# A change to a kernel

A Trainium2 kernel in raw Bass. Each change is traced through the code before it is run; then its result is given, and at the end why.

## The inputs

From the reference program:

~~~python
D_MODEL = 1024
BATCH = 1
SEQ = 1024
DEPTH = 2
GRID_W = 64
HEAD_DIM = D_MODEL // 16
GROUP_W = 4 * HEAD_DIM
MIX_WIDTH = 4 * GROUP_W
N_HEADS_A = 4
N_KV_A = 2
GQA_GROUP = N_HEADS_A // N_KV_A
N_HEADS_B = 4
MLA_Q_RANK = 3 * HEAD_DIM
MLA_KV_RANK = 2 * HEAD_DIM
MLA_NOPE = HEAD_DIM
MLA_ROPE = HEAD_DIM // 2
MLA_V = HEAD_DIM
N_HEADS_C = 4
DIFF_QK = HEAD_DIM // 2
DIFF_V = HEAD_DIM
N_HEADS_D = 4
NA_ROWS_MAX = 8
NA_COLS = 16
D_FF = 4 * D_MODEL
Q_BLOCK = 128
ROPE_BASE = 10000.0
EPS = 1e-6
A_COLS = (N_HEADS_A + 2 * N_KV_A) * HEAD_DIM
B_COLS = MLA_Q_RANK + MLA_KV_RANK + MLA_ROPE
C_COLS = 3 * GROUP_W
D_COLS = 3 * GROUP_W
IN_COLS = A_COLS + B_COLS + C_COLS + D_COLS
SPLITS = (A_COLS, A_COLS + B_COLS, A_COLS + B_COLS + C_COLS)
kernel_name = 'hybrid_parallel_heads_encoder'
_drawn_inputs = setup_inputs
def setup_inputs(seed: int = 0) -> dict:
    key = jax.random.key(seed)
    ks = jax.random.split(key, 26)
    L = DEPTH
    def dense(k, fan_in, fan_out):
        return jax.random.normal(k, (L, fan_in, fan_out), jnp.float32) * fan_in ** -0.5
    def gain(k, dim):
        return 1.0 + 0.02 * jax.random.normal(k, (L, dim), jnp.float32)
    def small(k, shape, sc):
        return sc * jax.random.normal(k, shape, jnp.float32)
    return {
        'x': jax.random.normal(ks[0], (BATCH, SEQ, D_MODEL), jnp.float32),
        'norm_mix_pre': gain(ks[1], D_MODEL),
        'norm_mix_post': gain(ks[2], D_MODEL),
        'norm_mlp_pre': gain(ks[3], D_MODEL),
        'norm_mlp_post': gain(ks[4], D_MODEL),
        'w_in': dense(ks[5], D_MODEL, IN_COLS),
        'a_q_norm': gain(ks[6], HEAD_DIM),
        'a_k_norm': gain(ks[7], HEAD_DIM),
        'b_cq_norm': gain(ks[8], MLA_Q_RANK),
        'b_ckv_norm': gain(ks[9], MLA_KV_RANK),
        'b_w_uq': dense(ks[10], MLA_Q_RANK, N_HEADS_B * (MLA_NOPE + MLA_ROPE)),
        'b_w_ukv': dense(ks[11], MLA_KV_RANK, N_HEADS_B * (MLA_NOPE + MLA_V)),
        'c_lambda_q1': small(ks[12], (L, DIFF_QK), 0.1),
        'c_lambda_k1': small(ks[13], (L, DIFF_QK), 0.1),
        'c_lambda_q2': small(ks[14], (L, DIFF_QK), 0.1),
        'c_lambda_k2': small(ks[15], (L, DIFF_QK), 0.1),
        'd_rel_bias': small(ks[16], (L, N_HEADS_D, 2 * NA_ROWS_MAX - 1, 2 * NA_COLS - 1), 0.1),
        'g_out_a': gain(ks[17], GROUP_W),
        'g_out_b': gain(ks[18], GROUP_W),
        'g_out_c': gain(ks[19], DIFF_V),
        'g_out_d': gain(ks[20], GROUP_W),
        'w_out': dense(ks[21], MIX_WIDTH, D_MODEL),
        'w_up': dense(ks[22], D_MODEL, D_FF),
        'w_down': dense(ks[23], D_FF, D_MODEL),
    }
def setup_inputs(seed=0):
    import zlib
    import numpy as np
    out = dict(_drawn_inputs(seed))
    spreads = {}
    factors = {'norm_mix_post': 2.98,
     'norm_mlp_pre': 3.546,
     'norm_mlp_post': 3.646,
     'a_q_norm': 7.639,
     'a_k_norm': 7.103,
     'b_cq_norm': 8.0,
     'b_ckv_norm': 3.879,
     'c_lambda_q2': 3.657,
     'c_lambda_k2': 2.975,
     'g_out_a': 5.992,
     'g_out_b': 6.314,
     'g_out_c': 8.0,
     'g_out_d': 6.119}
    for name, (base, spread) in spreads.items():
        noise = np.random.default_rng([zlib.crc32(name.encode()), seed]).standard_normal(out[name].shape)
        drawn = base * np.exp(spread * noise) if base else spread * noise
        out[name] = __import__('jax').numpy.asarray(drawn.astype(out[name].dtype))
    for name, factor in factors.items():
        out[name] = (out[name] * factor).astype(out[name].dtype)
    return out
~~~

## The kernel

This version passes the check below. Parts that the changes do not touch are left out, as marked.

~~~python
from contextlib import ExitStack
import itertools
import math
import numpy as np
import concourse.bass as bass
from concourse import mybir
ALU = mybir.AluOpType
ACT = mybir.ActivationFunctionType
AX_X = mybir.AxisListType.X
F32 = mybir.dt.float32
F32R = mybir.dt.float32r
P = 128
SEQ, D, DEPTH = 1024, 1024, 2
NT = SEQ // P
KT = D // P
HALF = 512
HD = 64
GRID_W = 64
NHEAD = 4
B_Q, B_KV, B_ROPE = 3 * HD, 2 * HD, HD // 2
# ... lines 21 to 25 left out
NA_R, NA_C = 8, 16
REL_C = 2 * NA_C - 1
REL_R = 2 * NA_R - 1
REL_N = NHEAD * REL_R * REL_C
EPS = 1e-6
NEG = -1e30
MIN_START = 3.0e38
REL_PAD = 256
REL_ROW = REL_N + 2 * REL_PAD
GRID_H = SEQ // GRID_W
STRIP = P // GRID_H
REL_SPAN = REL_ROW + REL_C * GRID_H
SLOPES = [2.0 ** (-8.0 * (h + 1) / NHEAD) for h in range(NHEAD)]
def shape_constants():
    n = np.arange(SEQ)
    row, col = n % P // STRIP, n // P * STRIP + n % STRIP
# ... lines 42 to 50 left out
    cb, sb = both(angles(t, B_ROPE))
# ... lines 52 to 54 left out
    step = m // P * STRIP + m % STRIP - p % STRIP
    seen = (rows >= first) & (rows < first + NA_R) & (step - STRIP >= -(NA_C // 2)) & (step - STRIP < NA_C // 2)
    li = [0.8 - 0.6 * math.exp(-0.3 * l) for l in range(DEPTH)]
    tables = {
# ... lines 59 to 84 left out
        self.nc, self.base = nc, base
        self.spans = [[int(lo * 1024), int(hi * 1024)] for lo, hi in spans]
    def take(self, name, shape, dt=F32):
        size = 4 * math.prod(shape[1:])
        for span in self.spans:
            if span[1] - span[0] >= size:
                at, span[0] = span[0], span[0] + -(-size // 32) * 32
                return self.nc.alloc_sbuf_tensor_at(name, shape, dt, offset=self.base + at)
        raise ValueError(f"no room for {name}")
def build(nc, a, out):
    with ExitStack() as ctx:
        S = Sems(ctx, nc)
        x_copied = ctx.enter_context(nc.semaphore("x_copied"))
        rel_copied = ctx.enter_context(nc.semaphore("rel_copied"))
        names = itertools.count()
        def sb(c, name, shape, dt=F32):
            return c.enter_context(nc.sbuf_tensor(name, shape, dt))
        def ps(c, name, shape, dt=F32):
            return c.enter_context(nc.psum_tensor(f"{name}{next(names)}", shape, dt))
        def end_stage():
            S.next_stage()
        def clear_last(pool):
            pool.sem_clear(S.range_of(1 - S.now))
        ident = sb(ctx, "ident", [P, P])
        fold = sb(ctx, "fold", [P, HD])
        eps_col = sb(ctx, "eps_col", [P, 1])
        h_hi = sb(ctx, "h_hi", [P, KT, SEQ], F32R)
        h_lo = sb(ctx, "h_lo", [P, KT, SEQ], F32R)
        SB_END = 224 * 1024 - 32
        BASE = -(-(SB_END - nc.sbuf_bytes_remaining) // 32) * 32
        TOP = (SB_END - BASE) / 1024
        def arena(*spans):
            return Arena(nc, BASE, *spans)
        rel_scratch = nc.dram_tensor("rel_scratch", (DEPTH, REL_ROW), F32).ap()
        rel_rows = nc.dram_tensor("rel_rows", (DEPTH, P, REL_SPAN), F32).ap()
        cd_qk = nc.dram_tensor("cd_qk", (8, 2, P, SEQ), F32R).ap()
        cd_v = nc.dram_tensor("cd_v", (NT, P, 2 * NHEAD, P), F32R).ap()
# ... lines 122 to 153 stand in the diff
                nc.tensor.matmul(o, w_hi, x_hi[:, tok], start=first, stop=False)
                nc.tensor.matmul(o, w_hi, x_lo[:, tok], start=False, stop=False)
# ... lines 156 to 161 left out
        def transposes(pe, dst, src_of, n=8):
            for i in range(n):
                last = nc.tensor.transpose(dst[:, i * P:(i + 1) * P], src_of(i), ident[:, :])
            return last
        def strip(x, t):
            return bass.AP(x.tensor, t * STRIP * D, [[GRID_W * D, GRID_H], [D, STRIP], [1, D]])
        def row_vector(src):
            return src.partition_broadcast(P)
        def root(act, ss, width):
            return nc.scalar.activation(ss, ss, ACT.Sqrt, scale=1.0 / width, bias=eps_col[:, 0:1])
        def rstd(dve, ss, step):
            nc.vector.reciprocal(ss, ss).then_inc(S["dve_step"], 1)
            dve.wait_ge(S["dve_step"], step + 1)
            return step + 1
        def by_feature(t):
            return t.rearrange("p (k n) -> p k n", k=KT)
        ROWS_FIRST = 6
        rows_first = arena((92, 104)).take("w_row_first", [P, ROWS_FIRST, HALF])
        def first_rows(sp, layer):
# ... lines 181 to 256 stand in the diff
            w_rows = (P, HD, P)
            with ExitStack() as c, nc.Block() as block:
# ... lines 259 to 275 left out
                src = arena((104, 128))
                b_h = src.take("b_src_h", [P, 3, SEQ], F32R)
                b_l = src.take("b_src_l", [P, 3, SEQ], F32R)
                at = arena((104, 128))
                gc_q = at.take("cos_q", [P, NT, HD])
                gs_q = at.take("sin_q", [P, NT, HD])
# ... lines 282 to 288 left out
                g_a = at.take("a_gain", [P, 2, HD])
# ... lines 290 to 297 left out
                cos_b = bt.take("cos_b", [P, NT, B_ROPE])
                sin_b = bt.take("sin_b", [P, NT, B_ROPE])
                g_b = bt.take("b_gain", [P, B_Q + B_KV])
                b_t1 = bt.take("b_t1", [P, B_ROPE])
                b_t2 = bt.take("b_t2", [P, B_ROPE])
                xb = bt.take("b_xn", [P, 2, 3 * P])
                cs = arena((134, 142)).take("cos_sin", [P, 2, SEQ])
                small = arena((142, TOP))
                b_st = small.take("b_st", [P, 2, NT])
# ... lines 307 to 312 stand in the diff
                row_dst = ((w1_h, w1_l), (w2_h, w2_l), (w1_h, w1_l))
# ... lines 314 to 319 stand in the diff
                    return u_ps[:, 2 * (u % 2):2 * (u % 2) + 2, :].rearrange("p a n -> p (a n)")
                def tokens(t):
                    return slice(t % NT * P, (t % NT + 1) * P)
                def head_values(g):
                    return B["v_s"][:, :, 4 * g:4 * g + 4, :].rearrange("p e t d -> p t e d")
                def value_products(g):
                    src = unit_out(g)
                    return src.rearrange("p (t e d) -> p t e d", t=4, e=NHEAD)
                @block.sync
                def _(sp):
                    def row(r):
                        if r >= ROWS_FIRST + 2:
                            sp.wait_ge(S["row_lo"], r - 1)
                        for d0, c0, n in row_cols[r // KT]:
                            sp.dma_start(row_raw[:, r % 2, d0:d0 + n], w[r % KT * P:(r % KT + 1) * P, c0:c0 + n]) \
                                .then_inc(S[f"row_landed{r % 2}"], 16)
# ... lines 336 to 344 left out
                        sp.dma_start(cd_v[t].bitcast(F32), vt[:, t % 2].bitcast(F32)).then_inc(S[f"v_spilled{t % 2}"], 16)
                    def spill_unit(u):
# ... lines 347 to 367 stand in the diff
                        nope = bw_raw[0:rows, k, 0:2, :].rearrange("p u (h d) -> p (u h) d", h=2)
                        rope = bw_raw[0:rows, k, 2, :].rearrange("p (e d) -> p e d", e=NHEAD)
                        swap = bw_raw[0:rows, k, 3, :].rearrange("p (e d) -> p e d", e=NHEAD)
                        sp.dma_start(nope, q_rows[:, :, 0:HD]).then_inc(S["copy_landed"], 16)
                        sp.dma_start(rope, q_rows[:, :, HD:QK]).then_inc(S["copy_landed"], 16)
                        sp.dma_start(swap[:, :, 0:half], q_rows[:, :, HD + half:QK]).then_inc(S["copy_landed"], 16)
                        sp.dma_start(swap[:, :, half:B_ROPE], q_rows[:, :, HD:HD + half]).then_inc(S["copy_landed"], 16)
                    for j in range(2):
                        sp.dma_start(bw_raw[:, 2, 2 * j:2 * j + 2, :].rearrange("p u (h d) -> p (u h) d", h=2),
                                     wkv[:, :, j * HD:(j + 1) * HD]).then_inc(S["copy_landed"], 16)
# ... lines 378 to 387 left out
                    for j in range(2):
                        for e in range(NHEAD):
                            sp.dma_start(cs[e * B_ROPE:(e + 1) * B_ROPE, j, :],
                                         a["cos_sin_b"][j * B_ROPE:(j + 1) * B_ROPE, :]).then_inc(S["table_landed"], 16)
# ... lines 392 to 401 left out
                    for e in range(NHEAD):
                        for dst, part in ((B["q_h"], rope_h), (B["q_l"], rope_l)):
                            sp.dma_start(dst[R0:R1, e, :].bitcast(F32), part[e * B_ROPE:(e + 1) * B_ROPE, :].bitcast(F32)) \
                                .then_inc(S["stack_landed"], 16)
                    for j in range(2):
                        sp.wait_ge(S[f"spilled{j}"], 2 * 16 * 4)
# ... lines 408 to 414 stand in the diff
                        pool.wait_ge(S["row_hi"], r + 1)
                        nc.gpsimd.tensor_tensor(lo[:, r % KT, :], row_source(r), hi[:, r % KT, :],
                                                ALU.subtract).then_inc(S["row_lo"], 1)
                    def unit_weight_low(u):
# ... lines 419 to 424 stand in the diff
                    unit_weight_low(1)
                    for k, rows in enumerate(w_rows):
                        pool.wait_ge(S["bw_hi"], k + 1)
                        nc.gpsimd.tensor_tensor(bw_l[0:rows, k, :, :], bw_raw[0:rows, k, :, :],
                                                bw_h[0:rows, k, :, :], ALU.subtract).then_inc(S["bw_lo"], 1)
                    for u in range(2, 8):
                        unit_weight_low(u)
                @block.tensor
                def _(pe):
                    def row_product(i, k):
                        hi, lo = row_dst[i // NT]
                        n = row_width[i // NT]
                        for x, wt in ((h_hi, hi), (h_hi, lo), (h_lo, hi)):
                            last = nc.tensor.matmul(u_ps[:, i % 4, 0:n], x[:, k, tokens(i)], wt[:, k, :],
                                                    start=(k == 0 and x is h_hi and wt is hi),
                                                    stop=(k == KT - 1 and x is h_lo))
                        if k == KT - 1:
                            last.then_inc(S["row_done"], 1)
                    def turn_back(j):
                        if j >= 2:
                            pe.wait_ge(S["back_lo"], j - 1)
                        if j < NT:
                            pe.wait_ge(S["res_done"], j + 1)
                            transposes(pe, t_ps[:, j % 2, :], lambda h: res[:, j % 2, h].rearrange("p a d -> p (a d)"), 6) \
                                .then_inc(S["back_done"], 1)
                        else:
# ... lines 451 to 461 stand in the diff
                            pe.wait_ge(S["row_taken"], i - 3)
                        for k in range(KT):
                            row_product(i, k)
                        if i - 2 < 2 * NT:
                            turn_back(i - 2)
# ... lines 467 to 482 left out
                    for u in range(8):
                        if u == 6:
# ... lines 485 to 487 left out
                            query_unit(3, t_ps[:, 1, :]).then_inc(S["rope_gemm"], 1)
# ... lines 489 to 491 left out
                        else:
                            pe.wait_ge(S["lo_done"], u - 1)
# ... lines 494 to 497 left out
                    for j in range(2):
                        pe.wait_ge(S["lo_done"], 7 + j)
                        key_unit(j, unit_out(j)).then_inc(S["kv_gemm"], 1)
                    pe.wait_ge(S["rope_done"], 1)
                    for j in range(2):
                        query_unit(j, t_ps[:, j, :]).then_inc(S["q_gemm"], 1)
# ... lines 504 to 507 left out
                def _(act):
                    def row_high(r):
# ... lines 510 to 515 stand in the diff
                            .then_inc(S["row_hi"], 1)
                    def a_square(t):
                        act.wait_ge(S["row_done"], t + 1)
                        if t >= 2:
                            act.wait_ge(S["sum_done"], t - 1)
                        nc.scalar.activation(sq[:, t % 2, :], u_ps[:, t % 4, 0:6 * HD], ACT.Square) \
                            .then_inc(S["square_done"], 1)
                        nc.scalar.activation(A["v_s"][:, :, t, 0:HD],
                                             u_ps[:, t % 4, 6 * HD:NA].rearrange("p (k d) -> p k d", k=2), ACT.Copy) \
                            .then_inc(S["a_v_hi"], 1)
                    def a_root(t):
                        act.wait_ge(S["sum_done"], t + 1)
                        root(act, ss[:, t % 2, :], HD).then_inc(S["root_done"], 1)
                    def back_high(j):
# ... lines 530 to 535 stand in the diff
                                                 ACT.Copy, scale=HD ** -0.5)
                            nc.scalar.activation(A["k_s"][:, :, tokens(j)],
                                                 t_ps[:, j % 2, HALF:6 * P].rearrange("p (h n) -> p h n", h=2),
                                                 ACT.Copy).then_inc(S["back_hi"], 1)
                        else:
                            nc.scalar.activation(b_h[:, :, tokens(j)],
                                                 t_ps[:, j % 2, 0:3 * P].rearrange("p (h n) -> p h n", h=3),
                                                 ACT.Copy).then_inc(S["back_hi"], 1)
                    def b_square(t):
# ... lines 545 to 547 left out
                        nc.scalar.activation(b_junk[:, B_Q:], x[:, B_Q:B_Q + B_KV], ACT.Square,
                                             accum_out=b_st[:, 1, t:t + 1]).then_inc(S["b_sq"], 1)
                        act.wait_ge(S["b_sq"], t + 1)
                        root(act, b_st[:, 0, t:t + 1], B_Q)
                        root(act, b_st[:, 1, t:t + 1], B_KV).then_inc(S["b_root"], 1)
# ... lines 553 to 563 left out
                    def unit_weight_high(u):
# ... lines 565 to 567 left out
                        nc.scalar.activation(u_h[:, u % 2], u_raw[:, u % 2], ACT.Copy).then_inc(S["w_hi"], 1)
                    def unit_high(u):
# ... lines 570 to 573 left out
                        nc.scalar.activation(st_h[:, u % 2, :], unit_out(u), ACT.Copy, scale=scale) \
                            .then_inc(S["hi_done"], 1)
                    def rope_high():
                        act.wait_ge(S["rope_done"], 1)
                        nc.scalar.activation(rope_h[:, :], roped[:, :], ACT.Copy).then_inc(S["rope_hi"], 1)
# ... lines 579 to 583 left out
                    def key_high(e):
                        act.wait_ge(S["kv_gemm"], e // 2 + 1)
                        nc.scalar.activation(B["k_h"][0:HD, e, :], unit_out(e // 2)[e % 2 * HD:(e % 2 + 1) * HD], ACT.Copy) \
                            .then_inc(S["k_hi"], 1)
                    def head_values_high(g):
# ... lines 589 to 603 stand in the diff
                        b_square(t)
                        if t < 4:
                            row_high(2 * KT + 2 * t)
                            row_high(2 * KT + 2 * t + 1)
                        back_high(NT + t - 2)
                    for t in range(NT):
# ... lines 610 to 614 left out
                        if t == 3:
                            act.wait_ge(S["copy_landed"], 16 * 10)
# ... lines 617 to 637 left out
                def _(dve):
                    step = [0]
                    def after(ins):
                        step[0] += 1
                        ins.then_inc(S["dve_step"], 1)
                        dve.wait_ge(S["dve_step"], step[0])
# ... lines 644 to 646 left out
                    def tables():
# ... lines 648 to 657 left out
                    def a_sums(t):
                        dve.wait_ge(S["square_done"], t + 1)
                        if t >= 2:
                            dve.wait_ge(S["row_taken"], t - 1)
                        nc.vector.tensor_reduce(ss[:, t % 2, :], sq[:, t % 2, :].rearrange("p (h d) -> p h d", d=HD),
                                                AX_X, ALU.add).then_inc(S["sum_done"], 1)
                    def a_norm(t):
# ... lines 665 to 731 left out
                    def unit_low(u):
                        dve.wait_ge(S["hi_done"], u + 1)
                        if u % 2:
                            ins = nc.vector.tensor_tensor(st_l[:, u % 2, :], unit_out(u), st_h[:, u % 2, :], ALU.subtract)
                        else:
                            scale = c_scale[:, u // 2:u // 2 + 1] if u < 4 else -HD ** -0.5
                            ins = nc.vector.scalar_tensor_tensor(out=st_l[:, u % 2, :], in0=unit_out(u), scalar=scale,
                                                                 in1=st_h[:, u % 2, :], op0=ALU.mult, op1=ALU.subtract)
                        ins.then_inc(S["lo_done"], 1)
                    def rope():
                        dve.wait_ge(S["table_landed"], 16 * 2 * NHEAD)
# ... lines 743 to 759 left out
                    def key_low(e):
                        dve.wait_ge(S["k_hi"], e + 1)
                        nc.vector.tensor_tensor(B["k_l"][0:HD, e, :], unit_out(e // 2)[e % 2 * HD:(e % 2 + 1) * HD],
                                                B["k_h"][0:HD, e, :], ALU.subtract).then_inc(S["k_lo"], 1)
                    def head_values_low(g):
# ... lines 765 to 777 stand in the diff
                        back_low(NT + t - 2)
                    for t in range(NT):
# ... lines 780 to 798 left out
        def attention_stage(tag, mem, maps, tiles, mix_cols, mix, fetch=None, values_landed=0, pool_work=None):
# ... lines 800 to 811 left out
            with ExitStack() as c, nc.Block() as block:
# ... lines 813 to 819 left out
                t_ps = ps(c, f"t_ps_{tag}", [P, 2, HALF])
# ... lines 821 to 824 left out
                    def _(sp):
                        fetch(sp)
                @block.gpsimd
                def _(pool):
                    clear_last(pool)
                    if pool_work is not None:
                        pool_work(pool)
# ... lines 832 to 942 left out
                    def after(ins):
                        step[0] += 1
                        ins.then_inc(S["dve_step"], 1)
                        dve.wait_ge(S["dve_step"], step[0])
# ... lines 947 to 1004 left out
                def _(sp):
                    fetch(sp)
# ... lines 1007 to 1128 left out
                    def after(ins):
                        step[0] += 1
                        ins.then_inc(S["dve_step"], 1)
                        dve.wait_ge(S["dve_step"], step[0])
# ... lines 1133 to 1176 left out
        def window_stage(mem, maps, tiles, mix_cols, mix, fetch, values_landed):
# ... lines 1178 to 1189 left out
            with ExitStack() as c, nc.Block() as block:
# ... lines 1191 to 1201 left out
                def _(pool):
                    clear_last(pool)
                @block.sync
                def _(sp):
                    fetch(sp)
# ... lines 1207 to 1302 left out
                def _(dve):
                    step = [0]
                    def after(ins):
                        step[0] += 1
                        ins.then_inc(S["dve_step"], 1)
                        dve.wait_ge(S["dve_step"], step[0])
                    def maximum(n):
# ... lines 1310 to 1313 left out
                        nc.vector.tensor_tensor_reduce(out=s, in0=s, in1=bias(m), scale=1.0, scalar=MIN_START,
                                                       op0=ALU.add, op1=ALU.min,
                                                       accum_out=nmax[:, n:n + 1]).then_inc(S["max_done"], 1)
# ... lines 1317 to 1329 left out
                    for n in range(n_all + 4):
                        if n + 3 < n_all:
                            maximum(n + 3)
                        if n < n_all:
                            low(n)
# ... lines 1335 to 1341 stand in the diff
                v = a[name][layer:layer + 1, :]
                return v if lo is None else v[:, lo:hi]
            mix = arena((48, 80)).take("mix", [P, NT, D])
            am = arena((0, 48))
            A = {"q_h": am.take("a_q_h", [P, 4, SEQ], F32R), "q_l": am.take("a_q_l", [P, 4, SEQ], F32R),
                 "k_s": am.take("a_k_s", [P, 2, SEQ], F32R), "v_s": am.take("a_v_s", [P, 2, NT, P], F32R)}
            B = {"q_h": h_hi[:, 0:NHEAD, :], "k_h": h_hi[:, NHEAD:2 * NHEAD, :],
# ... lines 1349 to 1364 left out
            inner = bm.take("bias_inner", [P, NHEAD, 3 * P])
            seen = bm.take("seen", [P, 3 * P])
            wo_raw = arena((104, 136)).take("wo_raw", [P, KT, D])
            oc = arena((136, 137))
            g_col = oc.take("o_g_col", [P, KT])
# ... lines 1370 to 1376 stand in the diff
            SUMS_IN_A = 17
            wd = a["w_down"][layer]
            def sum_blocks(j):
                raw = mix[:, 2 * (j % 2):2 * (j % 2) + 2, HALF:D].rearrange("p a (h n) -> p a h n", h=2)
                dst = mix[:, 4 + 2 * (j % 2):6 + 2 * (j % 2), HALF:D].rearrange("p a (h n) -> p a h n", h=2)
# ... lines 1382 to 1455 left out
            def fetch_d(sp):
# ... lines 1457 to 1459 left out
                for h in range(NHEAD):
                    for s in range(3):
                        at = REL_PAD + h * REL_R * REL_C + (NA_R - 1) * REL_C + NA_C - 1 + (s - 1) * STRIP
                        src = bass.AP(rel_rows.tensor, layer * (P * REL_SPAN) + at,
# ... lines 1464 to 1543 left out
                h_ps = ps(c, "h_ps", [P, D])
# ... lines 1545 to 1551 left out
                def _(pool):
                    clear_last(pool)
# ... lines 1554 to 1685 left out
                    def after(ins):
                        step[0] += 1
                        ins.then_inc(S["dve_step"], 1)
                        dve.wait_ge(S["dve_step"], step[0])
# ... lines 1690 to 1853 left out
                def _(pool):
                    clear_last(pool)
# ... lines 1856 to 1968 left out
                        transposes(pe, turned(s), lambda k: tile_of(s)[:, k * P:(k + 1) * P]).then_inc(S["tr_done"], 1)
# ... lines 1970 to 2112 left out
                    def after(ins):
                        step[0] += 1
                        ins.then_inc(S["dve_step"], 1)
                        dve.wait_ge(S["dve_step"], step[0])
# ... lines 2117 to 2294 left out
~~~

## The check

Each version is built for the chip and then run in the instruction-level simulator with its race detector on. The run must end, and the outputs must be finite and agree with the reference within bounds. A version can fail by a data race, a semaphore race, a deadlock, NaN or inf, wrong values, a read of memory that it has not written, or a refusal by the build. The simulator fills memory that was never written with NaN and refuses most reads of bytes that still belong to an earlier tile.

## Change 1, to the kernel above

~~~diff
--- before.py
+++ after.py
@@ -122,32 +122,6 @@
         NPAIR = FF // (2 * P)
         act_blocks = nc.dram_tensor("act_blocks", (7, NPAIR, P, HALF), F32).ap()
         down_sums = nc.dram_tensor("down_sums", (4, NPAIR, P, HALF), F32).ap()
-        with ExitStack() as c, nc.Block() as block:
-            zero = sb(c, "zero", [DEPTH, REL_PAD])
-            @block.scalar
-            def _(act):
-                act.wait_ge(S["const_landed"], 1)
-                for at in (0, REL_PAD + REL_N):
-                    act.dma_start(rel_scratch[:, at:at + REL_PAD], zero[:, :]).then_inc(S["copy_landed"], 16)
-                act.dma_start(rel_scratch[:, REL_PAD:REL_PAD + REL_N], a["d_rel_bias"]).then_inc(S["copy_landed"], 16)
-                act.wait_ge(S["copy_landed"], 48)
-            @block.vector
-            def _(dve):
-                nc.vector.memset(zero[:, :], 0.0).then_inc(S["const_landed"], 1)
-                nc.vector.memset(eps_col[:, :], EPS)
-            @block.gpsimd
-            def _(pool):
-                nc.gpsimd.memset(ident[:, :], 0.0).then_inc(S["pool_step"], 1)
-                nc.gpsimd.memset(fold[:, :], 0.0).then_inc(S["pool_step"], 1)
-                pool.wait_ge(S["pool_step"], 2)
-                nc.gpsimd.affine_select(out=ident[:, :], in_=ident[:, :], compare_op=ALU.not_equal, fill=1.0,
-                                        base=0, pattern=[[-1, P]], channel_multiplier=1)
-                nc.gpsimd.affine_select(out=fold[:, :], in_=fold[:, :], compare_op=ALU.not_equal, fill=1.0,
-                                        base=0, pattern=[[-1, HD]], channel_multiplier=1).then_inc(S["pool_step"], 1)
-                pool.wait_ge(S["pool_step"], 3)
-                nc.gpsimd.affine_select(out=fold[:, :], in_=fold[:, :], compare_op=ALU.not_equal, fill=1.0,
-                                        base=-HD, pattern=[[-1, HD]], channel_multiplier=1)
-        end_stage()
         def part_products(dst, w_hi, w_lo, x_hi, x_lo, first, last):
             for n in range(2):
                 o, tok = dst[:, n * HALF:(n + 1) * HALF], slice(n * HALF, (n + 1) * HALF)
@@ -181,76 +155,7 @@
             for r in range(ROWS_FIRST):
                 sp.dma_start(rows_first[:, r, :], a["w_in"][layer][r * P:(r + 1) * P, 0:HALF]) \
                     .then_inc(S["row_landed0"], 16)
-        def first_norm():
-            with ExitStack() as c, nc.Block() as block:
-                fm = arena((0, 48))
-                x = fm.take("x_first", [P, NT, D])
-                junk = fm.take("junk_first", [P, D])
-                gain = fm.take("gain_first", [P, D])
-                hn = fm.take("hn_first", [P, 2, D])
-                stat = arena((48, 80)).take("stat_first", [P, NT])
-                h_ps = ps(c, "h_ps_first", [P, 2, D])
-                @block.gpsimd
-                def _(pool):
-                    clear_last(pool)
-                @block.sync
-                def _(sp):
-                    for t in range(NT):
-                        sp.dma_start(x[:, t, :], strip(a["x"], t)).then_inc(S[f"x_landed{t}"], 16)
-                        if t == 0:
-                            sp.dma_start(gain[:, :], row_vector(a["norm_mix_pre"][0:1, :])) \
-                                .then_inc(S["gain_landed"], 16)
-                    first_rows(sp, 0)
-                    for l in range(DEPTH):
-                        dst = bass.AP(rel_rows.tensor, l * P * REL_SPAN,
-                                      [[STRIP * REL_SPAN + REL_C, GRID_H], [REL_SPAN + 1, STRIP], [1, REL_ROW]])
-                        src = bass.AP(rel_scratch.tensor, l * REL_ROW, [[0, GRID_H], [0, STRIP], [1, REL_ROW]])
-                        sp.dma_start(dst, src).then_inc(rel_copied, 16)
-                    for t in range(NT):
-                        sp.wait_ge(S[f"x_landed{t}"], 16)
-                        sp.dma_start(strip(out, t), x[:, t, :]).then_inc(x_copied, 16)
-                    sp.wait_ge(S["row_landed0"], 16 * ROWS_FIRST)
-                @block.tensor
-                def _(pe):
-                    for t in range(NT):
-                        pe.wait_ge(S["norm_done"], t + 1)
-                        if t >= 2:
-                            pe.wait_ge(S["lo_done"], t - 1)
-                        transposes(pe, h_ps[:, t % 2, :], lambda k, t=t: hn[:, t % 2, k * P:(k + 1) * P]) \
-                            .then_inc(S["tr_done"], 1)
-                @block.scalar
-                def _(act):
-                    for t in range(NT + 1):
-                        if t < NT:
-                            act.wait_ge(S[f"x_landed{t}"], 16)
-                            nc.scalar.activation(junk[:, :], x[:, t, :], ACT.Square,
-                                                 accum_out=stat[:, t:t + 1]).then_inc(S["square_done"], 1)
-                            act.wait_ge(S["square_done"], t + 1)
-                            root(act, stat[:, t:t + 1], D).then_inc(S["root_done"], 1)
-                        if t >= 1:
-                            act.wait_ge(S["tr_done"], t)
-                            nc.scalar.activation(h_hi[:, :, (t - 1) * P:t * P], by_feature(h_ps[:, (t - 1) % 2, :]),
-                                                 ACT.Copy).then_inc(S["hi_done"], 1)
-                @block.vector
-                def _(dve):
-                    step = 0
-                    dve.wait_ge(S["gain_landed"], 16)
-                    for t in range(NT + 1):
-                        if t < NT:
-                            dve.wait_ge(S["root_done"], t + 1)
-                            step = rstd(dve, stat[:, t:t + 1], step)
-                            if t >= 2:
-                                dve.wait_ge(S["tr_done"], t - 1)
-                            nc.vector.scalar_tensor_tensor(out=hn[:, t % 2, :], in0=x[:, t, :],
-                                                           scalar=stat[:, t:t + 1], in1=gain[:, :],
-                                                           op0=ALU.mult, op1=ALU.mult).then_inc(S["norm_done"], 1)
-                        if t >= 1:
-                            dve.wait_ge(S["hi_done"], t)
-                            nc.vector.tensor_tensor(h_lo[:, :, (t - 1) * P:t * P], by_feature(h_ps[:, (t - 1) % 2, :]),
-                                                    h_hi[:, :, (t - 1) * P:t * P], ALU.subtract) \
-                                .then_inc(S["lo_done"], 1)
-            end_stage()
-        def projection_stage(w, vec, wq, wkv, A, B):
+        def projection_stage(w, vec, wq, wkv, A, B, opening):
             q4, half = HD // 4, B_ROPE // 2
             NA, NB, QK = 8 * HD, B_Q + B_KV + B_ROPE, HD + B_ROPE
             R0, R1 = HD, HD + B_ROPE
@@ -307,6 +212,14 @@
                 c_scale = small.take("c_scale", [P, 2])
                 u_ps = ps(c, "u_ps_p", [P, 4, HALF])
                 t_ps = ps(c, "t_ps_p", [P, 2, SEQ])
+                if opening:
+                    fm = arena((0, 40))
+                    x = fm.take("x_first", [P, NT, D])
+                    junk = fm.take("junk_first", [P, D])
+                    gain = fm.take("gain_first", [P, D])
+                    hn = arena((134, 142)).take("hn_first", [P, 2, D])
+                    stat = small.take("stat_first", [P, NT])
+                    zero = arena((132, 133)).take("zero", [DEPTH, REL_PAD])
                 row_cols = [[(0, 0, NA)], [(0, B0, NB)],
                             [(0, C0 + 8 * HD, 4 * HD), (4 * HD, D0 + 8 * HD, 4 * HD)]]
                 row_width = (NA, NB, HALF)
@@ -314,6 +227,9 @@
                 unit_col = [base + j * 4 * HD + pair * P for base in (C0, D0) for pair in range(2) for j in range(2)]
                 def row_landed(r):
                     return 16 * ((r - ROWS_FIRST) // 2 + 1) if r < 16 else 80 + 32 * ((r - 16) // 2 + 1)
+                def first_row_landed(act, r):
+                    if opening and r < ROWS_FIRST:
+                        act.wait_ge(S[f"first_row_landed{r // 2}"], 32)
                 def row_source(r):
                     return rows_first[:, r, :] if r < ROWS_FIRST else row_raw[:, r % 2, 0:row_width[r // KT]]
                 def unit_out(u):
@@ -347,21 +263,61 @@
                         sp.wait_ge(S["lo_done"], u + 1)
                         for j, part in enumerate((st_h, st_l)):
                             sp.dma_start(cd_qk[u, j].bitcast(F32), part[:, u % 2, :].bitcast(F32)).then_inc(S[f"spilled{u % 2}"], 16)
-                    for dst, name in ((gc_q, "cos_a"), (gs_q, "sin_a")):
-                        sp.dma_start(dst[:, :, :], a[name].rearrange("(t p) d -> p t d", p=P)) \
-                            .then_inc(S["const_landed"], 16)
-                    for j, name in enumerate(("a_q_norm", "a_k_norm")):
-                        sp.dma_start(g_a[:, j, :], row_vector(vec(name))).then_inc(S["const_landed"], 16)
-                    for r in range(ROWS_FIRST, KT):
-                        row(r)
-                    for dst, name in ((cos_b, "cos_b"), (sin_b, "sin_b")):
-                        sp.dma_start(dst[:, :, :], a[name].rearrange("(t p) d -> p t d", p=P)) \
-                            .then_inc(S["gain_landed"], 16)
-                    sp.dma_start(g_b[:, 0:B_Q], row_vector(vec("b_cq_norm"))).then_inc(S["gain_landed"], 16)
-                    sp.dma_start(g_b[:, B_Q:], row_vector(vec("b_ckv_norm"))).then_inc(S["gain_landed"], 16)
-                    sp.dma_start(c_scale[:, :], a["c_scale"]).then_inc(S["gain_landed"], 16)
-                    for r in range(KT, 3 * KT):
-                        row(r)
+                    def a_tables():
+                        for dst, name in ((gc_q, "cos_a"), (gs_q, "sin_a")):
+                            sp.dma_start(dst[:, :, :], a[name].rearrange("(t p) d -> p t d", p=P)) \
+                                .then_inc(S["const_landed"], 16)
+                        for j, name in enumerate(("a_q_norm", "a_k_norm")):
+                            sp.dma_start(g_a[:, j, :], row_vector(vec(name))).then_inc(S["const_landed"], 16)
+                    def b_tables():
+                        for dst, name in ((cos_b, "cos_b"), (sin_b, "sin_b")):
+                            sp.dma_start(dst[:, :, :], a[name].rearrange("(t p) d -> p t d", p=P)) \
+                                .then_inc(S["gain_landed"], 16)
+                        sp.dma_start(g_b[:, 0:B_Q], row_vector(vec("b_cq_norm"))).then_inc(S["gain_landed"], 16)
+                        sp.dma_start(g_b[:, B_Q:], row_vector(vec("b_ckv_norm"))).then_inc(S["gain_landed"], 16)
+                        sp.dma_start(c_scale[:, :], a["c_scale"]).then_inc(S["gain_landed"], 16)
+                    def load_x():
+                        for t in range(NT):
+                            sp.dma_start(x[:, t, :], strip(a["x"], t)).then_inc(S[f"x_landed{t}"], 16)
+                            if t == 0:
+                                sp.dma_start(gain[:, :], row_vector(a["norm_mix_pre"][0:1, :])) \
+                                    .then_inc(S["first_gain_landed"], 16)
+                    def copy_x():
+                        for t in range(NT):
+                            sp.wait_ge(S[f"x_landed{t}"], 16)
+                            sp.dma_start(strip(out, t), x[:, t, :]).then_inc(x_copied, 16)
+                    def spread_biases():
+                        sp.wait_ge(S["zero_set"], 1)
+                        for lo in (0, REL_PAD + REL_N):
+                            sp.dma_start(rel_scratch[:, lo:lo + REL_PAD], zero[:, :]).then_inc(S["rel_landed"], 16)
+                        sp.dma_start(rel_scratch[:, REL_PAD:REL_PAD + REL_N], a["d_rel_bias"]) \
+                            .then_inc(S["rel_landed"], 16)
+                        sp.wait_ge(S["rel_landed"], 48)
+                        for l in range(DEPTH):
+                            dst = bass.AP(rel_rows.tensor, l * P * REL_SPAN,
+                                          [[STRIP * REL_SPAN + REL_C, GRID_H], [REL_SPAN + 1, STRIP], [1, REL_ROW]])
+                            src = bass.AP(rel_scratch.tensor, l * REL_ROW, [[0, GRID_H], [0, STRIP], [1, REL_ROW]])
+                            sp.dma_start(dst, src).then_inc(rel_copied, 16)
+                    if opening:
+                        load_x()
+                        for r in range(ROWS_FIRST, KT):
+                            row(r)
+                        a_tables()
+                        copy_x()
+                        for r in range(KT, 2 * KT):
+                            row(r)
+                        sp.wait_ge(S["x_turned"], NT)
+                        b_tables()
+                        spread_biases()
+                        for r in range(2 * KT, 3 * KT):
+                            row(r)
+                    else:
+                        a_tables()
+                        for r in range(ROWS_FIRST, KT):
+                            row(r)
+                        b_tables()
+                        for r in range(KT, 3 * KT):
+                            row(r)
                     sp.wait_ge(S["row_lo"], 3 * KT)
                     for k, rows in enumerate(w_rows[0:2]):
                         q_rows = wq[k * P:k * P + rows]
@@ -408,7 +364,21 @@
                     sp.wait_ge(S["stack_landed"], 16 * (2 + 2 * NHEAD))
                 @block.gpsimd
                 def _(pool):
-                    clear_last(pool)
+                    if not opening:
+                        clear_last(pool)
+                    def set_constants():
+                        nc.gpsimd.memset(ident[:, :], 0.0).then_inc(S["pool_step"], 1)
+                        nc.gpsimd.memset(fold[:, :], 0.0).then_inc(S["pool_step"], 1)
+                        pool.wait_ge(S["pool_step"], 2)
+                        nc.gpsimd.affine_select(out=ident[:, :], in_=ident[:, :], compare_op=ALU.not_equal, fill=1.0,
+                                                base=0, pattern=[[-1, P]], channel_multiplier=1) \
+                            .then_inc(S["ident_set"], 1)
+                        nc.gpsimd.affine_select(out=fold[:, :], in_=fold[:, :], compare_op=ALU.not_equal, fill=1.0,
+                                                base=0, pattern=[[-1, HD]], channel_multiplier=1) \
+                            .then_inc(S["pool_step"], 1)
+                        pool.wait_ge(S["pool_step"], 3)
+                        nc.gpsimd.affine_select(out=fold[:, :], in_=fold[:, :], compare_op=ALU.not_equal, fill=1.0,
+                                                base=-HD, pattern=[[-1, HD]], channel_multiplier=1)
                     def row_low(r):
                         hi, lo = row_dst[r // KT]
                         n = row_width[r // KT]
@@ -419,6 +389,8 @@
                         pool.wait_ge(S["w_hi"], u + 1)
                         nc.gpsimd.tensor_tensor(u_l[:, u % 2], u_raw[:, u % 2], u_h[:, u % 2], ALU.subtract) \
                             .then_inc(S["w_lo"], 1)
+                    if opening:
+                        set_constants()
                     for r in range(3 * KT):
                         row_low(r)
                     unit_weight_low(0)
@@ -451,11 +423,35 @@
                             pe.wait_ge(S["b_res"], j - NT + 1)
                             transposes(pe, t_ps[:, j % 2, :], lambda k: xb[:, j % 2, k * P:(k + 1) * P], 3) \
                                 .then_inc(S["back_done"], 1)
-                    for k in range(KT):
-                        pe.wait_ge(S["row_lo"], k + 1)
-                        row_product(0, k)
-                        row_product(1, k)
-                    for i in range(2, 3 * NT):
+                    def turn_x(t):
+                        pe.wait_ge(S["norm_done"], t + 1)
+                        if t >= 2:
+                            pe.wait_ge(S["h_lo_done"], t - 1)
+                        transposes(pe, t_ps[:, t % 2, :], lambda k, t=t: hn[:, t % 2, k * P:(k + 1) * P]) \
+                            .then_inc(S["x_turned"], 1)
+                    def opening_products():
+                        pe.wait_ge(S["ident_set"], 1)
+                        turn_x(0)
+                        turn_x(1)
+                        for i in range(4):
+                            pe.wait_ge(S["h_lo_done"], i + 1)
+                            for k in range(KT):
+                                if i == 0:
+                                    pe.wait_ge(S["row_lo"], k + 1)
+                                row_product(i, k)
+                                if i < 3 and k % 4 == 3:
+                                    turn_x(2 + 2 * i + k // 4)
+                        pe.wait_ge(S["h_lo_done"], NT)
+                        turn_back(0)
+                        turn_back(1)
+                    if opening:
+                        opening_products()
+                    else:
+                        for k in range(KT):
+                            pe.wait_ge(S["row_lo"], k + 1)
+                            row_product(0, k)
+                            row_product(1, k)
+                    for i in range(4 if opening else 2, 3 * NT):
                         if i % NT == 0:
                             pe.wait_ge(S["row_lo"], KT * (i // NT + 1))
                         if i >= 4:
@@ -510,6 +506,7 @@
                         hi = row_dst[r // KT][0]
                         if r >= 2 * KT:
                             act.wait_ge(S["row_done"], NT)
+                        first_row_landed(act, r)
                         if r >= ROWS_FIRST:
                             act.wait_ge(S[f"row_landed{r % 2}"], row_landed(r))
                         nc.scalar.activation(hi[:, r % KT, :], row_source(r), ACT.Copy) \
@@ -530,6 +527,8 @@
                         act.wait_ge(S["back_done"], j + 1)
                         if j == 0:
                             act.wait_ge(x_copied, 16 * NT)
+                            if opening:
+                                act.wait_ge(S["norm_done"], NT)
                         if j < NT:
                             nc.scalar.activation(A["q_h"][:, :, tokens(j)],
                                                  t_ps[:, j % 2, 0:HALF].rearrange("p (h n) -> p h n", h=4),
@@ -589,15 +588,53 @@
                         act.wait_ge(S["tt_done"], g + 1)
                         nc.scalar.activation(head_values(g)[:, :, :, 0:HD], value_products(g), ACT.Copy) \
                             .then_inc(S["tt_hi"], 1)
-                    for r in range(KT):
-                        row_high(r)
-                    for t in range(NT):
+                    def x_square(t):
+                        act.wait_ge(S[f"x_landed{t}"], 16)
+                        nc.scalar.activation(junk[:, :], x[:, t, :], ACT.Square,
+                                             accum_out=stat[:, t:t + 1]).then_inc(S["x_squared"], 1)
+                        act.wait_ge(S["x_squared"], t + 1)
+                        if t == 0:
+                            act.wait_ge(S["eps_set"], 1)
+                        root(act, stat[:, t:t + 1], D).then_inc(S["x_rooted"], 1)
+                    def h_high(t):
+                        act.wait_ge(S["x_turned"], t + 1)
+                        nc.scalar.activation(h_hi[:, :, tokens(t)], by_feature(t_ps[:, t % 2, :]),
+                                             ACT.Copy).then_inc(S["h_hi_done"], 1)
+                    def opening_norms():
+                        for r in range(ROWS_FIRST):
+                            act.dma_start(rows_first[:, r, :], w[r * P:(r + 1) * P, 0:HALF]) \
+                                .then_inc(S[f"first_row_landed{r // 2}"], 16)
+                        for t in range(5):
+                            x_square(t)
+                            if t >= 1:
+                                h_high(t - 1)
+                            if t < 4:
+                                row_high(2 * t)
+                                row_high(2 * t + 1)
+                        x_square(5)
+                        h_high(4)
+                        a_square(0)
+                        x_square(6)
+                        h_high(5)
+                        a_root(0)
+                        x_square(7)
+                        h_high(6)
+                        a_square(1)
+                        h_high(7)
+                        a_root(1)
+                    if opening:
+                        opening_norms()
+                    else:
+                        for r in range(KT):
+                            row_high(r)
+                    rows_at = 2 if opening else 0
+                    for t in range(rows_at, NT):
                         a_square(t)
-                        if t < 4:
-                            row_high(KT + 2 * t)
+                        if t < rows_at + 4:
+                            row_high(KT + 2 * (t - rows_at))
                         a_root(t)
-                        if t < 4:
-                            row_high(KT + 2 * t + 1)
+                        if t < rows_at + 4:
+                            row_high(KT + 2 * (t - rows_at) + 1)
                         if t >= 2:
                             back_high(t - 2)
                     for t in range(NT):
@@ -765,13 +802,50 @@
                         dve.wait_ge(S["tt_hi"], g + 1)
                         nc.vector.tensor_tensor(head_values(g)[:, :, :, HD:P], value_products(g),
                                                 head_values(g)[:, :, :, 0:HD], ALU.subtract).then_inc(S["tt_lo"], 1)
-                    nc.vector.memset(xb[:, :, B_Q + B_ROPE:2 * P], 0.0)
-                    tables()
-                    for t in range(NT):
+                    def x_norm(t):
+                        dve.wait_ge(S["x_rooted"], t + 1)
+                        after(nc.vector.reciprocal(stat[:, t:t + 1], stat[:, t:t + 1]))
+                        if t >= 2:
+                            dve.wait_ge(S["x_turned"], t - 1)
+                        nc.vector.scalar_tensor_tensor(out=hn[:, t % 2, :], in0=x[:, t, :],
+                                                       scalar=stat[:, t:t + 1], in1=gain[:, :],
+                                                       op0=ALU.mult, op1=ALU.mult).then_inc(S["norm_done"], 1)
+                    def h_low(t):
+                        dve.wait_ge(S["h_hi_done"], t + 1)
+                        nc.vector.tensor_tensor(h_lo[:, :, tokens(t)], by_feature(t_ps[:, t % 2, :]),
+                                                h_hi[:, :, tokens(t)], ALU.subtract).then_inc(S["h_lo_done"], 1)
+                    def opening_norms():
+                        nc.vector.memset(eps_col[:, :], EPS).then_inc(S["eps_set"], 1)
+                        nc.vector.memset(zero[:, :], 0.0).then_inc(S["zero_set"], 1)
+                        dve.wait_ge(S["first_gain_landed"], 16)
+                        x_norm(0)
+                        for t in range(1, 5):
+                            x_norm(t)
+                            h_low(t - 1)
+                        tables()
+                        x_norm(5)
+                        h_low(4)
+                        a_sums(0)
+                        x_norm(6)
+                        h_low(5)
+                        a_norm(0)
+                        x_norm(7)
+                        h_low(6)
+                        a_sums(1)
+                        h_low(7)
+                        a_norm(1)
+                    if opening:
+                        opening_norms()
+                    else:
+                        tables()
+                    for t in range(2 if opening else 0, NT):
                         a_sums(t)
                         a_norm(t)
                         if t >= 2:
                             back_low(t - 2)
+                    if opening:
+                        dve.wait_ge(S["x_turned"], NT)
+                    nc.vector.memset(xb[:, :, B_Q + B_ROPE:2 * P], 0.0)
                     dve.wait_ge(S["gain_landed"], 16 * 5)
                     for t in range(NT):
                         b_norm(t)
@@ -1335,7 +1409,6 @@
                         if n >= NT + 3 and (n - 3) % NT == 0:
                             divide((n - 3) // NT - 1)
             end_stage()
-        first_norm()
         for layer in range(DEPTH):
             final = layer == DEPTH - 1
             def vec(name, lo=None, hi=None):
@@ -1370,7 +1443,7 @@
             out_li = oc.take("o_li", [P, 2])
             W = HD // 2
             projection_stage(a["w_in"][layer], vec, a["b_w_uq"][layer].rearrange("r (e q) -> r e q", e=NHEAD),
-                             a["b_w_ukv"][layer].rearrange("r (e q) -> r e q", e=NHEAD), A, B)
+                             a["b_w_ukv"][layer].rearrange("r (e q) -> r e q", e=NHEAD), A, B, layer == 0)
             maps = [([lambda i, m=m: A["q_h"][:, m, i * P:(i + 1) * P], lambda i, m=m: A["q_l"][:, m, i * P:(i + 1) * P]],
                      [lambda x0, x1, m=m: A["k_s"][:, m // 2, x0:x1]] * 2, A["v_s"][:, m // 2]) for m in range(4)]
             Q = HALF // 2
~~~

### Trace

1. Hunks in order.
 - Constants block removed: `zero`, `eps_col`, `ident`, `fold`, the `rel_scratch` copies and one `end_stage()`.
 - `first_norm` removed: x, gain, hn, stat, h_ps, the layer 0 `first_rows` call, the rel_rows spread, the x copy, one `end_stage()`. `projection_stage` gains `opening`.
 - New buffers: x/junk/gain in (0,40), hn in (134,142), stat in `small`, zero in (132,133).
 - `first_row_landed`, for w rows 0 to 5.
 - SP order regrouped: `a_tables`, `b_tables`, `load_x`, `copy_x`, `spread_biases`.
 - Pool: no clear when opening; `set_constants` added.
 - PE: `turn_x` into t_ps and `opening_products` into u_ps.
 - ACT: row waits, a `norm_done` wait in `back_high`, `opening_norms`, loop from t=2.
 - DVE: `x_norm`, `h_low`, `opening_norms`; the xb memset moves after the A loop.
 - Call sites: `first_norm()` gone, `layer == 0` passed.

2. Space. x is 8·1024·4 = 32 KiB, junk 4, gain 4: exactly the 40 KiB of (0,40). hn is 2·1024·4 = 8 KiB, exactly (134,142). zero is 256·4 = 1 KiB, exactly (132,133). stat adds 32 bytes to `small`. PSUM: u_ps has 4 banks and t_ps 2·4 KiB, also 4 banks; the removed h_ps is not needed. Room exists as far as the lines show.

3. Does x collide with A? a_q_h is 0–16 KiB, a_q_l 16–32, a_k_s 32–40, a_v_s 40–48. `a_square(0)` writes only `A["v_s"]` early, at 40–48, clear of x, junk and gain. The first write into 0–40 is `back_high(0)`, which waits `x_copied` 128 and `norm_done` 8. That covers SP's reads of x and DVE's reads of x and gain. ACT's junk writes are covered by its own wait `x_squared` 8 in `x_square(7)`. `back_low` follows later on DVE. Closed.

4. Does hn collide with cs or the B tables? cs shares (134,142), and its load stands after `sp.wait_ge(S["row_lo"], 3 * KT)`. `b_tables` is issued only after `sp.wait_ge(S["x_turned"], NT)`, and the xb memset follows `dve.wait_ge(S["x_turned"], NT)`. So wherever bt lies over hn, its first writes come after PE's last read of hn. The xb pad columns 224..255 are still written before `b_norm(0)` on the same DVE queue, hence before `b_res` releases the transposes.

5. zero at 132–133: DVE writes it, `zero_set` 1 releases SP, and SP reads it late, in `spread_biases`. Whether another buffer used before then lies there depends on the omitted allocations. The printed ones do not: tables 104–128, cs and hn 134–142, small 142 up, rows_first 92–104. Stays unproven for the omitted ones.

6. Rows 0 to 5. ACT issues them, two per `first_row_landed{r // 2}`, and `row_high` waits 32: both full counts, so early engine completions cannot meet the wait. Rows 6 and 7 use `row_landed0/1` with `row_landed(6)` = 16·1 = 16. `row(6)` and `row(7)` have no wait since `r >= 8` fails. The old `row_landed0` increments by `first_rows` belonged to the preceding stage's range, so no count is missing here. Row 8 waits row_lo 7, protecting slot 0 from row 6. Closed.

7. Constants. `ident` is finished by the affine_select carrying `ident_set`, after both memsets (`pool_step` 2); PE waits `ident_set` before `turn_x(0)`. `eps_col` carries `eps_set`; ACT waits it before its first `root`, and later roots are on the same queue. `fold` reaches 3 before its last select; the last select has no increment, so a reader inside this same block with no wait on later Pool work would be unordered. No printed projection line reads fold; later stages stand in later blocks. Closed for the printed lines.

8. Stage parity. The opening is now the first stage, so there is nothing to clear; the next stage's `clear_last` clears this one. `first_gain_landed`, x_landed, rel_landed and first_row_landed are all waited to their full value inside the block. `rel_copied` and `x_copied` lie outside S. About 23 names are added; the capacity of S is not printed.

9. Pipeline trace, first trips. ACT: x_square(0), rows 0 and 1, x_square(1), h_high(0), which needs x_turned 1. PE: turn_x(0) needs norm_done 1, turn_x(1) norm_done 2; DVE supplies both, x_norm(1) standing before h_low(0). PE i=0 then waits h_lo_done 1 and row_lo 1..4. ACT supplies rows 2, 3 at t=1 after h_high(0); neither needs turn_x(2). After k=3, turn_x(2) needs norm_done 3 and h_lo_done 1: x_norm(2) waits x_turned 1. ACT t=3: h_high(2) needs x_turned 3, then rows 6, 7. PE k=4,5 use rows 4, 5 from t=2; k=6,7 use rows 6, 7; then turn_x(3). h_high(3) at t=4 follows. No cycle.

10. Middle. DVE after h_low(3) runs `tables()`, x_norm(5) (x_rooted 6, x_turned 4), h_low(4). ACT has x_square(5) before h_high(4), so x_rooted 6 arrives. PE i=1, k=3: turn_x(4) needs norm_done 5, h_lo_done 3; both stand. k=7: turn_x(5) needs norm_done 6 and h_lo_done 4. a_square(0) needs row_done 1, already given; a_sums(0) follows. x_norm(6) needs x_rooted 7 from x_square(6), before h_high(5). i=2: turn_x(6) needs norm_done 7, h_lo_done 5. a_root(0) needs sum_done 1, which DVE gives before x_norm(6).

11. Last. x_square(7) precedes h_high(6); x_norm(7) needs x_rooted 8 and x_turned 6. turn_x(7) needs norm_done 8 and h_lo_done 6. a_square(1) needs row_done 2, done. h_high(7), h_low(7) follow; a_root(1) needs sum_done 2, given by DVE before h_low(7). PE i=3 waits h_lo_done 4, then 8, then turn_back(0) and (1) on res_done 1 and 2. The main loop at i=4 waits row_taken 1 and runs turn_back(2), exactly the old sequence. The waits inside `a_norm` are left out.

12. PSUM sharing. t_ps slot t%2: ACT reads after x_turned t+1, DVE after h_hi_done t+1, PE rewrites for t+2 after h_lo_done t+1. The Trainium skill says two engines may not be in one bank and quadrant together; each handover is by semaphore. turn_back(0) reuses slots only after h_lo_done 8. row_product i uses bank i%4, each group alone there; interleaved transposes are in t_ps banks, so `first_mm` clears do not meet.

13. h_hi and h_lo: row_product i reads only `tokens(i)`, guarded by h_lo_done i+1, which follows h_hi_done i+1. hn slot: x_norm(t) waits x_turned t−1. stat: `x_squared`, `x_rooted`, then the `after` on the reciprocal, as a per-partition scalar requires.

14. Later SP trips. ACT from t=2 takes rows 8..15 at t=2..5, the same pairs as `KT + 2 * (t - rows_at)`. SP issues `copy_x` before row 8, waiting only on x landings, so `back_high(0)` is released. x_turned 8 does not depend on rows 8 up. `spread_biases` waits zero_set and rel_landed 48 = 3·16, so rel_rows is read from a landed rel_scratch. Row 16 waits row_lo 15. Row 16's conversion waits row_done 8. No cycle.

15. Weighing: no printed line fails. The riskiest access is `back_high` writing over x, closed by `act.wait_ge(S["norm_done"], NT)` beside `x_copied`. What remains unproven is the place of zero against omitted buffers, readers of fold, and the size of S. The forecast is a pass.

Verdict before the run: it passes the check (chance of passing: 77 in 100).

### Result

The version passed the check. It also gave the right result on a Trainium2 chip.

## Why change 1 passed

A near version failed with a semaphore race:

~~~text
SemaphoreRace: Activation (I-1687) waits for semaphore $151 event0_51 >= 16, which can be met by Activation (I-1675) (incremented it to 16) and also by Activation (I-1680) (incremented it to 96): on hardware the wait may pass after either.
~~~

From that version to this one:

~~~diff
--- before.py
+++ after.py
@@ -230,5 +230,5 @@
                 def first_row_landed(act, r):
                     if opening and r < ROWS_FIRST:
-                        act.wait_ge(S["first_row_landed"], 16 * (r + 1))
+                        act.wait_ge(S[f"first_row_landed{r // 2}"], 32)
                 def row_source(r):
                     return rows_first[:, r, :] if r < ROWS_FIRST else row_raw[:, r % 2, 0:row_width[r // KT]]
@@ -604,5 +604,5 @@
                         for r in range(ROWS_FIRST):
                             act.dma_start(rows_first[:, r, :], w[r * P:(r + 1) * P, 0:HALF]) \
-                                .then_inc(S["first_row_landed"], 16)
+                                .then_inc(S[f"first_row_landed{r // 2}"], 16)
                         for t in range(5):
                             x_square(t)
~~~

The place most easily broken is the load of the first six `w_in` rows. ACT issues six DMAs back to back into `rows_first`, and `row_high` converts one row per call.

In the near version all six counted on one semaphore, with the wait `16 * (r + 1)`. The message shows the wait for 16 (`I-1687`), which can be met by `I-1675` or by `I-1680`, whose increment brought it to 96, that is 6·16. These are likely the first and last row loads; the message gives no row. The Trainium skill's DMA page states the rule: a DMA's increments of 16 come from up to 16 engines that finish independently, so with several DMAs in flight on one semaphore a wait for a partial sum can pass before the intended DMA has landed.

In this version `first_row_landed{r // 2}` has two DMAs each, and `act.wait_ge(S[f"first_row_landed{r // 2}"], 32)` asks for both in full. No other increment reaches those semaphores, so 32 means both rows landed. The cost is that row 0 also waits for row 1. Rows 6 and 7 count on `row_landed0` and `row_landed1`, 16 each.

The reuse of the 0 to 40 KiB region is kept by the `x_copied` and `norm_done` waits in `back_high`.

The trace in hindsight. The forecast was right. Step 6 decided the risk that the near version exposes: two row loads per semaphore and a wait for 32, "both full counts". The last step named `back_high` over x as the riskiest access; that access is closed too, by `x_copied` at 128 and `norm_done` at 8.

Steps 5, 7, 8 and 11 left points to omitted lines: the place of `zero`, readers of `fold`, the capacity of S for 23 new names, and the waits in `a_norm`. The pass shows that the build had room and that none of these fails the check; the right result on the chip agrees.

To carry over. When a change issues several DMAs in flight, check that each wait on their semaphore asks for the sum of all increments that can be outstanding on it, except those ordered after the wait or after the increments that it counts; a wait for part of that sum needs a semaphore of its own.
